# A change to a kernel

A Trainium2 kernel in raw Bass. Each change is traced through the code before it is run; then its result is given, and at the end why.

## The inputs

From the reference program:

~~~python
D_MODEL = 1024
BATCH = 1
SEQ = 256
DEPTH = 2
DEC_BATCH = 8
DEC_SEQ = 1
PAST_LEN = 2048
PAGE_SIZE = 128
RWKV_HEADS = 8
RWKV_HEAD_DIM = 64
RWKV_WIDTH = RWKV_HEADS * RWKV_HEAD_DIM
DECAY_LORA = 64
ICLR_LORA = 64
GATE_LORA = 128
GN_EPS = 64e-5
MLA_HEADS = 8
QK_NOPE_DIM = 64
QK_ROPE_DIM = 32
V_HEAD_DIM = 64
MLA_WIDTH = MLA_HEADS * V_HEAD_DIM
Q_LORA = 256
KV_LORA = 128
ROPE_THETA = 10000.0
MLA_SCALE = (QK_NOPE_DIM + QK_ROPE_DIM) ** -0.5
Q_BLOCK = 128
RWKV_PROJ = 3 * RWKV_WIDTH + DECAY_LORA + ICLR_LORA + GATE_LORA
MLA_PROJ = Q_LORA + KV_LORA + QK_ROPE_DIM
IN_PROJ = RWKV_PROJ + MLA_PROJ
MIX_WIDTH = RWKV_WIDTH + MLA_WIDTH
N_MEM = 256
MEM_HEADS = 4
MEM_HEAD_DIM = D_MODEL // MEM_HEADS
D_FF = 2816
RMS_EPS = 1e-6
kernel_name = 'hymba_rwkv7_mla_macaron_step'
~~~

The reference program's inputs, by name, type and shape:

~~~text
x_prompt: float32 [1, 256, 1024]
x_sample: float32 [8, 1, 1024]
cache_ckv: float32 [2, 160, 128, 128]
cache_krope: float32 [2, 160, 128, 32]
state_wkv: float32 [2, 8, 8, 64, 64]
state_shift: float32 [2, 8, 1792]
cache_mem_k: float32 [2, 8, 256, 4, 256]
cache_mem_v: float32 [2, 8, 256, 4, 256]
page_table: int32 [8, 16]
mem_prompt: float32 [1, 256, 1024]
norm_ffn1: float32 [2, 1024]
ffn1_w_gate: float32 [2, 1024, 2816]
ffn1_w_up: float32 [2, 1024, 2816]
ffn1_w_down: float32 [2, 2816, 1024]
norm_mix: float32 [2, 1024]
w_in: float32 [2, 1024, 2208]
shift_mu: float32 [2, 1792]
rwkv_w0: float32 [2, 512]
rwkv_w_up: float32 [2, 64, 512]
rwkv_a0: float32 [2, 512]
rwkv_a_up: float32 [2, 64, 512]
rwkv_g_up: float32 [2, 128, 512]
rwkv_k_k: float32 [2, 512]
rwkv_k_a: float32 [2, 512]
rwkv_r_k: float32 [2, 8, 64]
rwkv_gn_w: float32 [2, 512]
rwkv_gn_b: float32 [2, 512]
mla_q_norm: float32 [2, 256]
mla_w_uq: float32 [2, 256, 768]
mla_kv_norm: float32 [2, 128]
mla_w_uk: float32 [2, 128, 8, 64]
mla_w_uv: float32 [2, 128, 8, 64]
w_out: float32 [2, 1024, 1024]
norm_cross: float32 [2, 1024]
norm_mem: float32 [2, 1024]
mem_w_q: float32 [2, 1024, 1024]
mem_w_k: float32 [2, 1024, 1024]
mem_w_v: float32 [2, 1024, 1024]
mem_w_o: float32 [2, 1024, 1024]
norm_ffn2: float32 [2, 1024]
ffn2_w_gate: float32 [2, 1024, 2816]
ffn2_w_up: float32 [2, 1024, 2816]
ffn2_w_down: float32 [2, 2816, 1024]
norm_final: float32 [1024]
~~~

## The kernel

This version passes the check below. Parts that the changes do not touch are left out, as marked.

~~~python
from contextlib import ExitStack
import numpy as np
import concourse.bass as bass
from concourse import mybir
ALU = mybir.AluOpType
ACT = mybir.ActivationFunctionType
AX = mybir.AxisListType
F32 = mybir.dt.float32
I32 = mybir.dt.int32
P = 128
DEPTH, D, SEQ, NS = 2, 1024, 256, 8
NT = SEQ + NS
KD = D // P
FF = 2816
KF = FF // P
HT = NT // 2
KH = KD // 2
PAIRS = KD // 2
PARTS = (4, 4, 3)
NU, NC3 = KF, 3 * PAIRS
# ... lines 21 to 29 left out
CHUNK = 64
LEVELS = 6
MH, MD, NM = 4, 256, 256
MLA_SCALE = (NOPE + ROPE) ** -0.5
MEM_SCALE = MD ** -0.5
# ... lines 35 to 37 left out
VEC = {}
# ... lines 39 to 42 left out
NV = sum(t for _, t in VEC.values())
# ... lines 44 to 48 left out
NC_ = sum(t for _, t in CON.values())
# ... lines 50 to 66 left out
UNITS = [(0, 0, 4), (0, 4, 4)] + [(1, h, 2) for h in range(0, H, 2)]
class Signal:
    def __init__(self, name, sem, total, where, unit):
        self.name, self.sem, self.unit, self.where = name, sem, unit, where
        self.base, self.per = total
        self.count = {"before": 0, "layer": 0, "after": 0}
    def by(self, instruction, times=1):
        instruction.then_inc(self.sem, self.unit)
        self.count[self.where["phase"]] += times
    def grant(self, engine):
        engine.sem_inc(self.sem, self.unit)
        self.count["before"] += 1
    def at(self, k):
        phase = self.where["phase"]
        if phase == "before":
            return self.sem, self.unit * k
        if phase == "after":
            return self.sem, self.unit * (self.base + DEPTH * self.per + k)
        return self.sem, self.where["layer"] * (self.unit * self.per) + (k + self.base) * self.unit
class Milestone:
    def __init__(self, shared, places):
        self.shared, self.known, self.places = shared, places, []
    def by(self, instruction):
        self.shared.by(instruction)
        self.places.append(self.shared.count["layer"])
    def at(self, k):
        places = self.places if len(self.places) >= k else self.known
        return self.shared.at(places[k - 1] if places else 1)
# ... lines 95 to 105 left out
class Chain:
    def __init__(self, engine, done):
        self.engine, self.done = engine, done
    def __call__(self, instruction, signal=None):
        signal = signal or self.done
        signal.by(instruction)
        events = len(signal.places) if isinstance(signal, Milestone) else signal.count[signal.where["phase"]]
        self.engine.wait_ge(*signal.at(events))
class Region:
    def __init__(self, tensor, start, end):
        self.tensor, self.at, self.end = tensor, start, end
# ... lines 117 to 126 left out
def build(nc, t, totals):
    ctx = ExitStack()
    where = {"phase": "before", "layer": 0}
    signals, milestones = {}, {}
    def signal(name):
        if name in MILESTONE_OF:
            if name not in milestones:
                milestones[name] = Milestone(signal(MILESTONE_OF[name]), totals.get(name, []))
            return milestones[name]
        if name not in signals:
            unit = 16 if "loaded" in name or "spread" in name or "stored" in name else 1
            signals[name] = Signal(name, ctx.enter_context(nc.semaphore(name)), totals.get(name, (0, 0)), where, unit)
        return signals[name]
    def sbuf(name, shape, dtype=F32):
        return ctx.enter_context(nc.sbuf_tensor(name, shape, dtype))
    with ctx:
        ctx.enter_context(nc.allow_non_contiguous_dma("small strided pieces"))
        bank = [ctx.enter_context(nc.psum_tensor(f"bank{i}", [P, 512], F32)) for i in range(8)]
        con = sbuf("con", [P, NC_])
        vectors = sbuf("vectors", [P, DEPTH * NV + KD])
        vec = sbuf("vec", [P, NV])
        ones = sbuf("ones", [P, P])
        xT = sbuf("xT", [P, KD, NT])
        hT = sbuf("hT", [P, KD, NT])
        sq = sbuf("sq", [P, KD, NT])
        rstd = sbuf("rstd", [P, NT])
# ... lines 153 to 158 left out
        spare = sbuf("spare", [P, 1])
        page_table = sbuf("page_table", [1, NS * JS], I32)
        ARENA = 25140
        arena = sbuf("arena", [P, ARENA])
# ... lines 163 to 168 left out
        def v(name, k=0):
            at, _ = VEC[name]
# ... lines 171 to 176 left out
        squares, mem_squares, mem_r = sq[:, 2, :], sq[:, 3, :], sq[:, 4, 0:NM]
        r = Region(arena, 0, ARENA)
        hidden = r.take(KF, NT)
        silu = r.take(2, NT)
        hidden_t = r.take(KF // 2, 4, HT)
        sums = [r.take(3, KH * P) for _ in range(2)]
# ... lines 183 to 209 left out
        h_t = r.take(4, KH, HT)
# ... lines 211 to 257 left out
        kk = r.take(NJ, NT)
# ... lines 259 to 273 left out
        gate, bonus = w1, small[:, 0:NJ * NT].rearrange("p (j t) -> p j t", j=NJ)
# ... lines 275 to 285 left out
        def load_page(engine, loaded, layer, b, j, at, times=1):
# ... lines 287 to 303 left out
        unit_slots = far_units + [ring_a[:, u].rearrange("p g k n -> p (g k n)") for u in range(2)]
        down_all = ring_b[:].rearrange("p u k n -> p (u k n)")
        down_at = [4 * P * sum(PARTS[:c]) for c in range(4)]
        down_slots = [down_all[:, down_at[c]:down_at[c + 1]] for c in range(3)]
        product = [(bank[3 * u], bank[3 * u + 1], bank[3 * u + 2]) for u in range(2)]
        scratch = sq[:, 3:KD, :].rearrange("p k n -> p (k n)")
        left = [scratch[:, 660 * u:660 * u + 2 * HT] for u in range(2)]
        right = [scratch[:, 660 * u + 2 * HT:660 * u + 660] for u in range(2)]
        first_product, crossed = scratch[:, 660:660 + HT], scratch[:, 660 + HT:660 + 3 * HT]
        def quarter(slot, i, j):
            n = slot.shape[1] // 4
            return slot[:, n * (2 * i + j):n * (2 * i + j) + n]
        def tile_of(part, k):
            return part[:, P * k:P * k + P]
        def halves(ap):
            return ap[:, 0:HT], ap[:, HT:NT]
# ... lines 320 to 328 left out
        def mm(out, lhsT, rhs, start=True, stop=True):
            return nc.tensor.matmul(out, lhsT, rhs, start=start, stop=stop)
# ... lines 331 to 333 left out
        def wait_apart(engine, *waits):
            for s, value in waits:
                engine.wait_ge(s, value)
            if engine.engine in kept:
                engine.reg_alu(kept[engine.engine], kept[engine.engine], 16 * 3, ALU.bitwise_and)
# ... lines 339 to 344 stand in the diff
        @block.sync
        def _(sp):
            where["phase"] = "before"
            loaded = signal("inputs_loaded")
# ... lines 349 to 357 stand in the diff
                with sp.Fori(0, NU // 4) as i:
                    for n in range(4):
                        sp.wait_ge(*signal("unit_used").at(NU * f - 1 + 4 * i + n))
                        signal(f"unit_loaded{n}").by(sp.dma_start(
                            unit_slots[n], gu[layer, 4 * i + n + 2].rearrange("p g k n -> p (g k n)")), NU // 4)
                sp.wait_ge(loaded.sem, 16 * 3)
                for m in range(PAIRS):
                    for n in range(3):
                        sp.wait_ge(*signal("part_used").at(NC3 * f + max(0, 3 * (m - 1) + n + 1)))
# ... lines 367 to 378 left out
            def blocks(layer):
                for n in range(C_BLOCKS):
                    if n == C_OUT:
                        for b in range(2, NS):
                            sp.wait_ge(*(signal("pv_ready").at(b - 3) if b > 3 else signal("proj_ready").at(18)))
                            sp.sem_inc(signal("record_free").sem, 1)
                            _, numbers = nc.values_load_multi_w_load_instructions(
# ... lines 386 to 389 left out
                        sp.wait_ge(*signal("pv_ready").at(7))
                        sp.sem_inc(signal("record_free").sem, 1)
                    if n != C_EARLY:
                        m, slot, _ = place(n)
                        sp.wait_ge(*(used(m - C_SLOTS) if m >= C_SLOTS else signal("cross_ready").at(0)))
                        signal(f"block_loaded{slot}").by(
                            sp.dma_start(ring_c[:, slot], t["blocks"][layer, n]))
                    if n == C_OUT + 1:
                        sp.wait_ge(*signal("operands_ready").at(2))
                        for b in range(2):
                            signal(f"mem_k_loaded{b}").by(
                                sp.dma_start(mem_slot(b), t["mem_k"][layer, b].rearrange("p a b -> p (a b)")))
            where["phase"] = "layer"
            with sp.Fori(0, DEPTH) as layer:
                where["layer"] = layer
# ... lines 405 to 410 stand in the diff
                sp.wait_ge(*signal(name).at(done))
                signal("y_stored").by(sp.dma_start(t["y"][:, a:b, :], hT[:, a:b, :]))
            sp.wait_ge(*signal("y_stored").at(3))
        @block.gpsimd
        def _(pool):
# ... lines 416 to 421 stand in the diff
                where["layer"] = layer
                wait_apart(pool, signal("mix_added").at(0),
                           signal("cross_added").at(0))
                wait_apart(pool, signal("unit_used").at(3))
# ... lines 426 to 433 left out
                for b in range(2, NS):
# ... lines 435 to 437 left out
                    _, numbers = nc.values_load_multi_w_load_instructions(
# ... lines 439 to 463 left out
                wait_apart(pool, (signal("constants_loaded").sem, 16))
# ... lines 465 to 509 left out
            for k in range(5, KD):
                signal("final_share").by(nc.gpsimd.tensor_tensor(hT[:, k, :], hT[:, k, :], rstd[:], ALU.mult))
        @block.tensor
# ... lines 513 to 518 stand in the diff
            def ffn(f):
                def multiply(out, weights, operands, start=True, stop=True, ready=None):
                    for k, rhs in enumerate(operands):
                        for name, at in (ready or {}).get(k, ()):
                            pe.wait_ge(*signal(name).at(at))
                        last = nc.tensor.matmul(out, tile_of(weights, k), rhs, start=start and k == 0,
                                                stop=stop and k == len(operands) - 1, skip_group_check=True)
                    return last
                def h_half(j, half):
# ... lines 528 to 570 stand in the diff
                    d = 3 * m + c
                    s3, s2, s4 = (sums[(e + c) % 2][:, kind, 0:PARTS[c] * P] for kind in range(3))
                    first, last = c == 0, c == 2
# ... lines 574 to 578 left out
                    pe.wait_ge(*signal(f"down_loaded{c}").at(PAIRS * f + m + 1))
                    pe.wait_ge(*signal("hidden_ready").at(NU * f + 2 * (qs[-1] + 1)))
                    multiply(x[:, 0:HT], quarter(w, 0, 0), h(0, 0), first, last)
                    pe.wait_ge(*signal("part_sums_begun").at(NC3 * f + d + 1))
                    multiply(y[:, 0:HT], quarter(w, 1, 0), ht(0), first, last)
                    multiply(x[:, HT:2 * HT], quarter(w, 0, 1), h(1, 0), False, last)
                    pe.wait_ge(*signal("part_sums_ready").at(NC3 * f + d + 1))
                    multiply(x[:, 2 * HT:3 * HT], s2, ht(2), False, last)
# ... lines 587 to 601 stand in the diff
                        if e:
                            pe.wait_ge(*signal("unit_read").at(NU * f + NU))
                        pe.wait_ge(*signal("pair_read").at(PAIRS * f + 2 * i + e - 1))
                        for c in range(3):
                            part(2 * i + e, e, c, PAIRS // 2)
            def block_of(n):
# ... lines 608 to 610 left out
                _, slot, k = place(n)
                pe.wait_ge(*signal(f"block_loaded{slot}").at(k))
                return ring_c[:, slot, :]
            def project(first, tile, n, rhs, ready, width=NT, h=None):
# ... lines 615 to 618 left out
                for k in range(KD):
                    if h is not None and tile == 0:
                        pe.wait_ge(*signal("h_ready").at(h + k + 1))
# ... lines 622 to 624 left out
            def gate(n):
# ... lines 626 to 642 left out
            def mixing():
                pe.wait_ge(signal("constants_loaded").sem, 16)
                pe.wait_ge(*signal("pair_read").at(PAIRS - 1))
                w = block_of(C_IN).rearrange("p (u k n) -> p u k n", u=2, k=KD)
                for ks in (range(0, 6), range(6, KD)):
                    for n in range(2):
                        for k in ks:
                            if n == 0:
                                pe.wait_ge(*signal("h_ready").at(k + 1))
                            last = nc.tensor.matmul(bank[n][:, 0:NT], w[:, n, k, :], hT[:, k, :], start=k == 0,
# ... lines 653 to 660 stand in the diff
                    project(C_IN, n, n % 4, hT, "proj_ready")
                    if n == 5:
                        pe.wait_ge(*signal("mla_sq_ready").at(2))
# ... lines 664 to 719 left out
            def attention():
                def prompt_scores(u):
                    qt, h0, nh = UNITS[u]
# ... lines 723 to 737 left out
                def prompt_values(u):
# ... lines 739 to 745 left out
                    else:
                        two = rhs.rearrange("p (h k q) -> p h k q", h=2, k=2)
# ... lines 748 to 1066 left out
            def cross():
                for n in range(KD):
                    if n >= 4:
                        pe.wait_ge(*signal("mq_out").at(n - 3))
                    if n == 5:
                        pe.wait_ge(*signal("squares_added").at(2 * KD))
                        sum_squares(memory=True)
                    project(C_Q, n, n % 4, hx, "mq_ready", h=KD)
                    if n == 0:
                        pe.wait_ge(*signal("squares_added").at(KD))
# ... lines 1077 to 1172 left out
                for n in range(KD):
                    if n >= 4:
                        pe.wait_ge(*signal("cross_added").at(n - 3))
# ... lines 1176 to 1186 left out
                rwkv()
                mix_out()
                cross()
                ffn(1)
# ... lines 1191 to 1197 stand in the diff
            def run(out, in_, func=ACT.Copy, done=None, **more):
                chain(nc.scalar.activation(out, in_, func, **more), signal(done) if done else None)
            def root(ap):
                k = signal("root_ready").count[where["phase"]] + 1
                act.wait_ge(*signal("inverse_ready").at(k))
                run(ap, ap, ACT.Sqrt, "root_ready")
            def root_of_norm(width=NT):
                run(spare[:, 0:1], spare[:, 0:1], ACT.Sqrt)
                root(rstd[:, 0:width])
            def ffn(f):
                def copies(u, n, which, times=1):
                    a, c, bd = product[u]
                    for k, out, in_ in ((1, left[u][:, 0:HT], a[:, 0:HT]), (2, right[u][:, 2 * HT:3 * HT], c[:, 0:HT]),
                                        (3, left[u][:, HT:2 * HT], a[:, 0:HT]), (4, right[u][:, 0:2 * HT], bd[:, 0:2 * HT])):
                        if k in which:
                            act.wait_ge(*signal(f"product{k}_ready").at(NU * f + n + 1))
                            signal(f"copied{k}").by(nc.scalar.activation(out, in_, ACT.Copy), times)
# ... lines 1215 to 1234 stand in the diff
                    ACT.Square, "mla_sq_ready")
                run(sq[:, QT, :], ckv, ACT.Square, "mla_sq_ready")
                root(mla_r[:, 0, :])
                root(mla_r[:, 1, :])
# ... lines 1239 to 1276 left out
                def latents(u):
                    qt, h0, nh = UNITS[u]
# ... lines 1279 to 1294 left out
                def gate_rows(first):
                    act.wait_ge(*signal("gate_up").at(first // 2 + 1))
# ... lines 1297 to 1330 left out
            def rwkv():
# ... lines 1332 to 1334 left out
                def tokens(first, n):
                    for e in range(first, first + n):
                        act.wait_ge(*signal("tok_turned").at(e + 1))
                        if e < 8:
                            T, kind, b = turns[e]
# ... lines 1340 to 1376 left out
            def cross():
                root_of_norm()
                root(mem_r)
                def rows(n):
                    return m_rows[:, 2 * n:2 * n + 2, :].rearrange("p b m -> p (b m)")
                def exponentials(u):
                    act.wait_ge(*signal("m_max_ready").at(u + 1))
                    for i in range(2):
                        cols = slice(i * NM, i * NM + NM)
                        run(m_prob[:, u, cols], bank[SCORE_BANKS[u]][:, cols], ACT.Exp, "m_exp_ready" if i else None,
                            scale=MEM_SCALE, bias=m_st[:, 2 + u, i:i + 1], accum_out=m_st[:, 6, 2 * u + i:2 * u + i + 1])
# ... lines 1388 to 1418 left out
                for k in range(KD):
                    act.wait_ge(*signal("mo_ready").at(k + 1))
                    run(o[:, k, 0:SEQ], bank[SCORE_BANKS[k % 4]][:, 0:SEQ], done="mo_out")
                    if k >= 4:
                        n = k - 4
                        act.wait_ge(*signal("mo_turned").at(n + 1))
                        for b in range(2):
                            run(o[:, :, SEQ + 2 * n + b].rearrange("p (h t) -> p t h", t=2),
                                bank[(2, 3, 6, 7)[n]][:, 256 * b:256 * b + 256].rearrange(
# ... lines 1428 to 1438 stand in the diff
                where["layer"] = layer
                ffn(0)
                root_of_norm()
# ... lines 1442 to 1448 left out
        def _(dve):
# ... lines 1450 to 1452 left out
            def tt(out, a, b, op, done=None):
                chain(nc.vector.tensor_tensor(out, a, b, op), out_of(done))
# ... lines 1455 to 1469 left out
            def over(ap, *shape):
                return ap.rearrange("p (o n) -> p o n", o=1).broadcast_to(list(shape))
# ... lines 1472 to 1479 left out
            def stats(n, out, width=NT, into=6):
                dve.wait_ge(*signal("sumsq_ready").at(n))
                ts(out, bank[into][:, 0:width], 1.0 / D, ALU.mult, RMS_EPS, ALU.add)
                root_of_inverse(out)
            def add_square(src, into, part):
# ... lines 1485 to 1550 stand in the diff
                    dve.wait_ge(*signal("first_copied").at(PAIRS * f + m + 1))
                    tt(y[:, 0:NT].rearrange("p (a t) -> p a t", a=2), over(first_product, P, 2, HT),
                       one[:, HT:3 * HT].rearrange("p (a t) -> p a t", a=2), ALU.add)
                    tt(crossed.rearrange("p (a t) -> p a t", a=2), over(y[:, HT:NT], P, 2, HT),
                       two[:, 0:2 * HT].rearrange("p (a t) -> p a t", a=2), ALU.add)
                    tt(y[:, HT:3 * HT], crossed, three[:, 0:2 * HT], ALU.add)
                    tt(y[:, 3 * HT:4 * HT], crossed[:, HT:2 * HT], two[:, 0:HT], ALU.add, "pair_read")
# ... lines 1558 to 1602 stand in the diff
                add_pair(PAIRS - 1)
            def mixing():
                dve.wait_ge(signal("constants_loaded").sem, 16)
# ... lines 1606 to 1655 left out
                def sums(j):
# ... lines 1657 to 1672 left out
                for g in range(4):
                    rows = slice(32 * g, 32 * g + 32)
# ... lines 1675 to 1677 left out
                def row_maxima(u):
                    qt, _, nh = UNITS[u]
# ... lines 1680 to 1691 left out
                def normalise(u):
                    qt, _, nh = UNITS[u]
# ... lines 1694 to 1826 left out
            def rwkv():
# ... lines 1828 to 1861 left out
                def begin(T):
                    dve.wait_ge(*signal("at_ready").at(T + 1))
                    for o in range(2):
                        tt(X[T][:, NJ * o:NJ * o + NJ, :], bank[4 * T + 2 + o][:, 0:256].rearrange("p (j n) -> p j n", j=NJ),
                           over(c("neg0"), P, NJ, CHUNK), ALU.mult, "at_out" if o else None)
                    tt(X[T], X[T], over(c("eye"), P, H, CHUNK), ALU.add, "x_out")
# ... lines 1868 to 1894 left out
                for n in range(4):
                    T, cc = n // 2, n % 2
                    rows = slice(CHUNK * cc, CHUNK * cc + CHUNK)
# ... lines 1898 to 1933 left out
            def cross():
# ... lines 1935 to 1937 left out
                for n in range(KD):
# ... lines 1939 to 1943 left out
                    if n == 4:
                        dve.wait_ge(*signal("sumsq_ready").at(4))
# ... lines 1946 to 1980 left out
                clear(squares)
                for n in range(KD):
                    dve.wait_ge(*signal("cross_ready").at(n + 1))
# ... lines 1984 to 1992 stand in the diff
            chain(nc.vector.memset(ones[:], 1.0), signal("ones_ready"))
            dve.wait_ge(*signal("inputs_loaded").at(3))
# ... lines 1995 to 2026 stand in the diff
            where["phase"] = "after"
            stats(1, rstd[:])
            for k in range(KD):
# ... lines 2030 to 2033 left out
def lay_out_constants():
    con = np.zeros((P, NC_), np.float32)
    def put(name, a):
        at, n = CON[name]
# ... lines 2038 to 2071 left out
def kernel(**inputs):
# ... lines 2073 to 2076 left out
    def cols(w, n):
        _, k, m = w.shape
        return w.reshape(L, k // P, P, m // n, n).transpose(0, 3, 2, 1, 4)
    def rows(v):
        return v.reshape(L, -1, P).transpose(0, 2, 1)
    arrays = {"constants": lay_out_constants()}
    for f in ("ffn1", "ffn2"):
        arrays[f"{f}_gu"] = np.stack([cols(a[f"{f}_w_gate"], P), cols(a[f"{f}_w_up"], P)], 3)
        down = cols(a[f"{f}_w_down"], P).reshape(L, PAIRS, 2, P, KF // 2, 2, P).transpose(0, 1, 3, 2, 5, 4, 6)
        ends = np.cumsum((0,) + PARTS)
        arrays[f"{f}_down"] = np.concatenate(
            [down[..., ends[c]:ends[c + 1], :].reshape(L, PAIRS, P, -1) for c in range(3)], 3)
    w_in = a["w_in"]
    q0 = RW * P
    w_in = np.concatenate([w_in[:, :, q0:q0 + QT * P + CL]] + [w_in[:, :, q0 + QT * P + CL:]] * 4
                          + [w_in[:, :, j * P:j * P + P] for j in MIXED], 2)
    def pairs(w):
        t = cols(w, P)
        return t.reshape(L, t.shape[1] // 2, 2, P, KD, P).transpose(0, 1, 3, 2, 4, 5).reshape(L, -1, P, 2 * D)
# ... lines 2096 to 2118 left out
    arrays = {k: np.ascontiguousarray(v) for k, v in arrays.items()}
# ... lines 2120 to 2123 left out
    for _ in range(2):
# ... lines 2125 to 2141 left out
    return tuple(np.ascontiguousarray(o) for o in out)
~~~

## The check

Each version is built for the chip and then run in the instruction-level simulator with its race detector on. The run must end, and the outputs must be finite and agree with the reference within bounds. A version can fail by a data race, a semaphore race, a deadlock, NaN or inf, wrong values, a read of memory that it has not written, or a refusal by the build. The simulator fills memory that was never written with NaN and refuses most reads of bytes that still belong to an earlier tile.

## Change 1, to the kernel above

~~~diff
--- before.py
+++ after.py
@@ -339,6 +339,11 @@
         def keep_register(engine):
             kept[engine.engine] = engine.alloc_register("kept")
             engine.reg_mov(kept[engine.engine], 16 * 3)
+        def stage(engine, layer, name):
+            again = engine.alloc_register(name)
+            engine.reg_mov(again, 0)
+            engine.reg_alu(again, again, layer, ALU.add)
+            where["layer"] = engine.snap(again, min_val=0, max_val=DEPTH - 1)
         def use_register(engine):
             engine.wait_ge(signal("inputs_loaded").sem, engine.snap(kept[engine.engine]))
         block = ctx.enter_context(nc.Block())
@@ -349,9 +354,13 @@
             loaded.by(sp.dma_start(vectors[:], t["vectors"]))
             loaded.by(sp.dma_start(xT[:], t["x"]))
             loaded.by(sp.dma_start(page_table[:], t["page_table"]))
+            def load_first(layer):
+                signal("unit_loaded2").by(sp.dma_start(
+                    unit_slots[2], t["ffn1_gu"][layer, 0].rearrange("p g k n -> p (g k n)")))
+            load_first(0)
             def ffn(f, layer):
                 gu, down = t[f"ffn{f + 1}_gu"], t[f"ffn{f + 1}_down"]
-                for n in range(2):
+                for n in range(1 - f, 2):
                     sp.wait_ge(*signal("unit_used").at(NU * f))
                     signal(f"unit_loaded{2 + n}").by(sp.dma_start(
                         unit_slots[2 + n], gu[layer, n].rearrange("p g k n -> p (g k n)")))
@@ -405,6 +414,8 @@
                 ffn(0, layer)
                 blocks(layer)
                 ffn(1, layer)
+                sp.wait_ge(*signal("unit_used").at(2 * NU))
+                load_first(1 - layer)
             sp.sem_inc(signal("record_free").sem, 1)
             where["phase"] = "after"
             for name, done, a, b in (("final_ready", 3, 0, 3), ("final_share", 3, 5, 8), ("final_ready", 5, 3, 5)):
@@ -416,6 +427,9 @@
             chain = Chain(pool, signal("pool_step"))
             stored = signal("stored")
             where["phase"] = "before"
+            pool.wait_ge(*signal("unit_loaded2").at(1))
+            pool.wait_ge(*signal("product1_ready").at(1))
+            signal("constants_loaded").by(pool.dma_start(con[:], t["constants"]))
             where["phase"] = "layer"
             keep_register(pool)
             with pool.Fori(0, DEPTH) as layer:
@@ -513,6 +527,10 @@
         def _(pe):
             def sum_squares(into=6, memory=False):
                 signal("sumsq_ready").by(mm(bank[into][:, 0:NT], ones[:], mem_squares if memory else squares))
+            def sum_rows(into=6):
+                for n, rows in enumerate((squares, sq[:, 0, :], sq[:, 1, :])):
+                    last = mm(bank[into][:, 0:NT], ones[:], rows, n == 0, n == 2)
+                signal("sumsq_ready").by(last)
             def keep_warm(times, n=7):
                 for _ in range(times):
                     mm(bank[n][:, 0:NT], ones[:], con[:, 0:NT])
@@ -528,43 +546,67 @@
                     return [halves(hT[:, KH * j + k, :])[half] for k in range(KH)]
                 def h_sum(kind):
                     return [h_t[:, kind, k, :] for k in range(KH)]
-                def unit(slot, u, n, loads, times=1, first=False):
+                def unit(slot, u, n, loads, times=1):
                     a, c, bd = product[u]
                     w = unit_slots[slot]
                     s3, s2, s4 = (sums[u][:, kind, :] for kind in range(3))
-                    h0, t0 = 24 if f else 0, KD if f else 0
-                    pe.wait_ge(*signal(f"unit_loaded{slot}").at(loads))
-                    if not first:
-                        pe.wait_ge(*signal("unit_read").at(NU * f + n - 1))
-                    signal("product1_ready").by(multiply(a[:, 0:HT], quarter(w, 0, 0), h_half(0, 0),
-                                         ready={k: [("h_ready", h0 + k + 1 - KD)] for k in range(KH)} if first == 1 else None),
-                                times)
-                    pe.wait_ge(*signal("unit_sums_begun").at(NU * f + n + 1))
-                    if first == 1 and f:
+                    at = NU * f + n + 1
+                    def p1(ready=None):
+                        pe.wait_ge(*signal(f"unit_loaded{slot}").at(loads))
+                        signal("product1_ready").by(multiply(a[:, 0:HT], quarter(w, 0, 0), h_half(0, 0), ready=ready), times)
+                    def p5(ready=None):
+                        pe.wait_ge(*signal("unit_sums_begun").at(at))
+                        signal("product2_ready").by(multiply(c[:, 0:HT], quarter(w, 1, 0), h_sum(0), ready=ready), times)
+                    def p2(ready=None):
+                        multiply(bd[:, 0:HT], quarter(w, 0, 1), h_half(1, 0), ready=ready)
+                    def p6():
+                        pe.wait_ge(*signal("unit_sums_ready").at(at))
+                        pe.wait_ge(*signal("copied1").at(at))
+                        signal("product3_ready").by(multiply(a[:, 0:HT], s2, h_sum(2), start=False), times)
+                    def p4():
+                        signal("product4_ready").by(multiply(bd[:, HT:NT], quarter(w, 1, 1), h_sum(3)), times)
+                    def p3():
+                        pe.wait_ge(*signal("copied2").at(at))
+                        signal("product5_ready").by(multiply(c[:, 0:HT], s4, h_half(1, 1), start=False), times)
+                    def p7():
+                        pe.wait_ge(*signal("copied3").at(at))
+                        signal("unit_used").by(multiply(a[:, 0:HT], s3, h_sum(1), start=False), times)
+                    return p1, p5, p2, p6, p4, p3, p7
+                def begin():
+                    h0, t0 = 24 if f else 0, 4 if f else 0
+                    one = unit(2, 0, 0, (NU // 4 + 1) * f)
+                    two = unit(3, 1, 1, (NU // 4 + 1) * f + 1)
+                    if f:
+                        pe.wait_ge(*signal("cross_added").at(5))
+                    else:
+                        pe.wait_ge(*signal("pair_read").at(-1))
+                    p1, p5, p2, p6, p4, p3, p7 = one
+                    p1({k: [("h_ready", h0 + k + 1 - KD)] for k in range(KH)})
+                    if f:
                         pe.wait_ge(*signal("cross_added").at(6))
-                    signal("product2_ready").by(multiply(c[:, 0:HT], quarter(w, 1, 0), h_sum(0),
-                                         ready={k: [("t_ready", t0 + k + 1 - KD)] for k in range(KH)} if first == 1 else None),
-                                times)
-                    if first == 1:
-                        for k in range(KH, KD):
-                            pe.wait_ge(*signal("h_ready").at(h0 + k + 1 - KD))
-                    last = multiply(bd[:, 0:HT], quarter(w, 0, 1), h_half(1, 0))
-                    if first == 1:
-                        for k in range(KH, KD):
-                            pe.wait_ge(*signal("t_ready").at(t0 + k + 1 - KD))
-                    pe.wait_ge(*signal("unit_sums_ready").at(NU * f + n + 1))
-                    pe.wait_ge(*signal("copied2").at(NU * f + n + 1))
-                    signal("product3_ready").by(multiply(a[:, 0:HT], s2, h_sum(2), start=False), times)
-                    if first == 1:
-                        if f:
-                            pe.wait_ge(*signal("squares_added").at(3 * KD))
-                        else:
-                            pe.wait_ge(*signal("part_added").at(0))
+                    p5({k: [("t_ready", t0 + k // 2 + 1 - 4)] for k in (0, 2)})
+                    if f:
+                        pe.wait_ge(*signal("cross_added").at(8))
+                    else:
+                        pe.wait_ge(*signal("pair_read").at(0))
+                    two[0]()
+                    p2({k: [("h_ready", h0 + KH + k + 1 - KD)] for k in range(KH)})
+                    pe.wait_ge(*signal("unit_sums_ready").at(NU * f + 1))
+                    p3()
+                    if f:
+                        pe.wait_ge(*signal("squares_added").at(3 * KD))
                         sum_squares()
-                    signal("product4_ready").by(multiply(bd[:, HT:NT], quarter(w, 1, 1), h_sum(3)), times)
-                    signal("product5_ready").by(multiply(c[:, 0:HT], s4, h_half(1, 1), start=False), times)
-                    pe.wait_ge(*signal("copied3").at(NU * f + n + 1))
-                    signal("unit_used").by(multiply(a[:, 0:HT], s3, h_sum(1), start=False), times)
+                    else:
+                        pe.wait_ge(*signal("part_added").at(0))
+                        pe.wait_ge(*signal("last_squared").at(0))
+                        sum_rows()
+                    for k in range(2):
+                        pe.wait_ge(*signal("t_ready").at(t0 + k - 1))
+                    p6()
+                    p4()
+                    p7()
+                    for product_of in two[1:]:
+                        product_of()
                 def part(m, e, c, times):
                     x, y, z = product[e]
                     w = down_slots[c]
@@ -587,15 +629,13 @@
                     multiply(y[:, HT:2 * HT], s3, ht(1), False, last)
                     multiply(z[:, 0:HT], s4, h(1, 1), first, last)
                     signal("part_used").by(multiply(z[:, HT:2 * HT], quarter(w, 1, 1), ht(3), False, last), times)
-                if f:
-                    pe.wait_ge(*signal("cross_added").at(5))
-                else:
-                    pe.wait_ge(*signal("pair_read").at(-1))
-                for n in range(2):
-                    unit(2 + n, n, n, (NU // 4 + 1) * f + 1, first=n + 1)
+                begin()
                 with pe.Fori(0, NU // 4) as i:
                     for n in range(4):
-                        unit(n, n % 2, 4 * i + n + 2, (NU // 4 + n // 2) * f + i + 1 + n // 2, NU // 4)
+                        pe.wait_ge(*signal("unit_read").at(NU * f + 4 * i + n + 1))
+                        for product_of in unit(n, n % 2, 4 * i + n + 2,
+                                               (NU // 4 + n // 2) * f + i + 1, NU // 4):
+                            product_of()
                 wait_apart(pe, signal("unit_read").at(NU * f + NU - 1))
                 with pe.Fori(0, PAIRS // 2) as i:
                     for e in range(2):
@@ -653,8 +693,9 @@
                                                     stop=k == KD - 1, skip_group_check=True)
                         if ks.stop == KD:
                             signal("proj_ready").by(last)
-                pe.wait_ge(*signal("part_added").at(PAIRS))
-                sum_squares()
+                pe.wait_ge(*signal("part_added").at(PAIRS - 1))
+                pe.wait_ge(*signal("last_squared").at(1))
+                sum_rows()
                 for n in range(2, 18):
                     if n >= 4:
                         pe.wait_ge(*signal("proj_out").at(n - 3))
@@ -1191,7 +1232,8 @@
             use_register(pe)
             where["phase"] = "after"
             pe.wait_ge(*signal("part_added").at(0))
-            sum_squares()
+            pe.wait_ge(*signal("last_squared").at(0))
+            sum_rows()
         @block.scalar
         def _(act):
             chain = Chain(act, signal("act_step"))
@@ -1215,20 +1257,27 @@
                 def gated(u, n, times=1):
                     act.wait_ge(*signal("gate_scaled").at(NU * f + n + 1))
                     signal("silu_ready").by(nc.scalar.activation(silu[:, u, :], silu[:, u, :], ACT.Silu), times)
-                copies(0, 0, (1, 2))
-                root_of_norm()
-                copies(0, 0, (3, 4))
+                run(spare[:, 0:1], spare[:, 0:1], ACT.Sqrt)
+                copies(0, 0, (1, 2, 3, 4))
+                root(rstd[:, 0:NT])
+                run(spare[:, 0:1], spare[:, 0:1], ACT.Silu)
+                copies(1, 1, (1,))
                 gated(0, 0)
-                copies(1, 1, (1, 2, 3, 4))
-                gated(1, 1)
+                copies(1, 1, (2, 3, 4))
+                wait_apart(act, signal("product4_ready").at(NU * f + 2))
                 with act.Fori(0, NU // 4) as i:
                     for n in range(4):
-                        copies(n % 2, 4 * i + n + 2, (1, 2, 3, 4), NU // 4)
-                        gated(n % 2, 4 * i + n + 2, NU // 4)
+                        copies(n % 2, 4 * i + n + 2, (1,), NU // 4)
+                        gated((n + 1) % 2, 4 * i + n + 1, NU // 4)
+                        copies(n % 2, 4 * i + n + 2, (2, 3, 4), NU // 4)
+                gated(1, NU - 1)
                 for m in range(PAIRS):
                     act.wait_ge(*signal("part_used").at(NC3 * f + 3 * m + 3))
                     act.wait_ge(*signal("pair_read").at(PAIRS * f + m))
                     signal("first_copied").by(nc.scalar.activation(first_product, product[m % 2][0][:, 0:HT], ACT.Copy))
+                act.wait_ge(*signal("last_added").at(f + 1))
+                signal("last_squared").by(nc.scalar.activation(
+                    sq[:, 0:2, :].rearrange("p a n -> p (a n)"), xT[:, KD - 2:KD, :].rearrange("p a n -> p (a n)"), ACT.Square))
             def mixing():
                 act.wait_ge(*signal("proj_out").at(3))
                 run(sq[:, 0:QT, :].rearrange("p a b -> p (a b)"), cq.rearrange("p a b -> p (a b)"),
@@ -1428,11 +1477,11 @@
                                     "p (t h x) -> p t h x", t=2, h=MH)[:, :, :, 0], done="mo_out" if b else None)
             where["phase"] = "before"
             act.wait_ge(*signal("inputs_loaded").at(3))
+            for k in range(KH, KD):
+                run(hT[:, k, :], xT[:, k, :], ACT.Copy, "h_scaled", scale=vectors[:, k:k + 1])
             run(sq[:].rearrange("p k n -> p (k n)"), xT[:].rearrange("p k n -> p (k n)"), ACT.Square, "x_squared")
             act.wait_ge(*signal("ones_ready").at(1))
             run(spare[:], ones[:, 0:1])
-            act.wait_ge(*signal("unit_loaded2").at(1))
-            signal("constants_loaded").by(act.dma_start(con[:], t["constants"]))
             act.wait_ge(*signal("part_added").at(1))
             where["phase"] = "layer"
             with act.Fori(0, DEPTH) as layer:
@@ -1485,66 +1534,62 @@
                 n = src.shape[-1]
                 tt(sq[:, part, 0:n], src, src, ALU.mult)
                 tt(into[:, 0:n], into[:, 0:n], sq[:, part, 0:n], ALU.add, "squares_added")
-            class Looped:
-                def __init__(self, per=0, i=0, times=1):
-                    self.base, self.per, self.i, self.times, self.n = signal("dve_step").count["layer"], per, i, times, 0
-                def __call__(self, out, x, y, op, done=None, at=None):
-                    self.n += done is None
-                    signal(done or "dve_step").by(nc.vector.tensor_tensor(out, x, y, op), self.times)
-                    dve.wait_ge(*(signal(done).at(at) if done else
-                                  signal("dve_step").at(self.base + self.per * self.i + self.n)))
-            def weight_sums(w, s, what, at, run):
+            def weight_sums(w, s, what):
                 s3, s2, s4 = s
-                run(s3, quarter(w, 0, 0), quarter(w, 1, 0), ALU.subtract)
-                run(quarter(w, 1, 0), quarter(w, 1, 0), quarter(w, 1, 1), ALU.add, f"{what}_sums_begun", at)
-                run(s2, quarter(w, 1, 0), quarter(w, 0, 0), ALU.subtract)
-                run(s4, quarter(w, 0, 1), s2, ALU.subtract, f"{what}_sums_ready", at)
-            def unit_sums(f, n, slot, u, loads, run):
-                dve.wait_ge(*signal(f"unit_loaded{slot}").at(loads))
+                tt(s3, quarter(w, 0, 0), quarter(w, 1, 0), ALU.subtract)
+                tt(quarter(w, 1, 0), quarter(w, 1, 0), quarter(w, 1, 1), ALU.add, f"{what}_sums_begun")
+                tt(s2, quarter(w, 1, 0), quarter(w, 0, 0), ALU.subtract)
+                tt(s4, quarter(w, 0, 1), s2, ALU.subtract, f"{what}_sums_ready")
+            def unit_sums(f, n):
+                slot, u = (n + 2) % 4, n % 2
+                loads = (NU // 4 + 1) * f + (n + 2) // 4 if slot > 1 else NU // 4 * f + (n + 2) // 4
+                dve.wait_ge(*signal(f"unit_loaded{slot}").at(loads + (slot == 3)))
                 dve.wait_ge(*signal("unit_used").at(NU * f + n - 1))
-                weight_sums(unit_slots[slot], [sums[u][:, kind, :] for kind in range(3)], "unit", NU * f + n + 1, run)
-            def token_sums(k, what, of, done):
-                kk = k % KH
-                lo, hi = halves(what[:, k, :])
-                t1, t3, t2, t4 = (of[:, kind, kk, :] for kind in range(4))
-                if k < KH:
+                weight_sums(unit_slots[slot], [sums[u][:, kind, :] for kind in range(3)], "unit")
+            def token_sums(m, what, of, done):
+                ks = slice(2 * (m % 2), 2 * (m % 2) + 2)
+                lo, hi = what[:, 2 * m:2 * m + 2, 0:HT], what[:, 2 * m:2 * m + 2, HT:NT]
+                t1, t3, t2, t4 = (of[:, kind, ks, :] for kind in range(4))
+                if m < 2:
                     tt(t1, hi, lo, ALU.subtract, done)
                 else:
-                    tt(t3, hi, what[:, kk, HT:NT], ALU.subtract)
+                    tt(t3, hi, what[:, ks, HT:NT], ALU.subtract)
                     tt(t2, hi, t1, ALU.subtract)
                     tt(t4, lo, t2, ALU.subtract, done)
             def ffn(f, gain):
-                def part_sums(d, run):
+                def part_sums(d):
                     c = d % 3
                     if d < 2:
                         dve.wait_ge(*signal("unit_used").at(NU * f + NU - 1 + d))
                     else:
                         dve.wait_ge(*signal("part_used").at(NC3 * f + d - 1))
                     dve.wait_ge(*signal(f"down_loaded{c}").at(PAIRS * f + d // 3 + 1))
-                    weight_sums(down_slots[c], [sums[d % 2][:, kind, 0:PARTS[c] * P] for kind in range(3)],
-                                "part", NC3 * f + d + 1, run)
-                def joined(u, n, q, run):
+                    weight_sums(down_slots[c], [sums[d % 2][:, kind, 0:PARTS[c] * P] for kind in range(3)], "part")
+                def joined(n):
+                    u, q = n % 2, n // 2
                     a, c, bd = product[u]
                     at = NU * f + n + 1
-                    gate, up = silu[:, u, :], hidden[:, 2 * q + u, :]
+                    gate, up = silu[:, u, :], hidden[:, n, :]
                     dve.wait_ge(*signal("copied4").at(at))
-                    run(gate[:, 0:HT], left[u][:, 0:HT], right[u][:, 0:HT], ALU.add)
+                    tt(gate[:, 0:HT], left[u][:, 0:HT], right[u][:, 0:HT], ALU.add)
                     dve.wait_ge(*signal("product5_ready").at(at))
-                    run(gate[:, HT:NT], left[u][:, HT:NT], c[:, 0:HT], ALU.add)
-                    run(gate, gate, rstd[:], ALU.mult, "gate_scaled", at)
+                    tt(gate[:, HT:NT], left[u][:, HT:NT], c[:, 0:HT], ALU.add)
+                    tt(gate, gate, rstd[:], ALU.mult, "gate_scaled")
                     dve.wait_ge(*signal("unit_used").at(at))
-                    run(up.rearrange("p (a t) -> p a t", a=2), right[u][:, HT:3 * HT].rearrange("p (a t) -> p a t", a=2),
-                        over(a[:, 0:HT], P, 2, HT), ALU.add, "unit_read", at)
+                    tt(up.rearrange("p (a t) -> p a t", a=2), right[u][:, HT:3 * HT].rearrange("p (a t) -> p a t", a=2),
+                       over(a[:, 0:HT], P, 2, HT), ALU.add, "unit_read")
                     dve.wait_ge(*signal("silu_ready").at(at))
-                    run(up, up, gate, ALU.mult)
+                    tt(up, up, gate, ALU.mult)
                     lo, hi = halves(up)
-                    t1, t3, t2, t4 = (hidden_t[:, q, kind, :] for kind in range(4))
+                    t1, t4 = hidden_t[:, q, 0, :], hidden_t[:, q, 3, :]
                     if u == 0:
-                        run(t1, hi, lo, ALU.subtract, "hidden_ready", at)
+                        tt(t1, hi, lo, ALU.subtract, "hidden_ready")
                     else:
-                        run(t3, hi, hidden[:, 2 * q, HT:NT], ALU.subtract)
-                        run(t2, hi, t1, ALU.subtract)
-                        run(t4, lo, t2, ALU.subtract, "hidden_ready", at)
+                        start = 2 * q * NT + HT
+                        apart = KF * NT + 2 * NT + 4 * q * HT - start
+                        both = arena[:, start:start + 2 * apart].rearrange("p (a n) -> p a n", a=2)[:, :, 0:HT]
+                        tt(hidden_t[:, q, 1:3, :], over(hi, P, 2, HT), both, ALU.subtract)
+                        tt(t4, lo, hidden_t[:, q, 2, :], ALU.subtract, "hidden_ready")
                 y = sq[:, 0:2, :].rearrange("p a n -> p (a n)")
                 def join_pair(m):
                     one, two, three = product[m % 2]
@@ -1558,45 +1603,39 @@
                 def add_pair(m):
                     rows = y.rearrange("p (a n) -> p a n", a=2)
                     stt(rows, rows, 0.5, over(rstd[:], P, 2, NT), ALU.mult, ALU.mult)
-                    tt(xT[:, 2 * m:2 * m + 2, :], xT[:, 2 * m:2 * m + 2, :], rows, ALU.add)
+                    tt(xT[:, 2 * m:2 * m + 2, :], xT[:, 2 * m:2 * m + 2, :], rows, ALU.add,
+                       "last_added" if m == PAIRS - 1 else None)
                     for n in (2 * m, 2 * m + 1):
                         ts(hT[:, n, :], xT[:, n, :], gain(n), ALU.mult, done="h_ready")
-                    tt(rows, xT[:, 2 * m:2 * m + 2, :], xT[:, 2 * m:2 * m + 2, :], ALU.mult)
-                    tt(squares, squares, rows[:, 0, :], ALU.add)
-                    tt(squares, squares, rows[:, 1, :], ALU.add, "part_added")
+                    if m < PAIRS - 1:
+                        tt(rows, xT[:, 2 * m:2 * m + 2, :], xT[:, 2 * m:2 * m + 2, :], ALU.mult)
+                        tt(squares, squares, rows[:, 0, :], ALU.add)
+                        tt(squares, squares, rows[:, 1, :], ALU.add, "part_added")
                     if f:
-                        for n in (2 * m, 2 * m + 1):
-                            token_sums(n, hT, h_t, "t_ready")
-                plain = Looped()
-                if f == 0:
-                    unit_sums(f, 0, 2, 0, 1, plain)
+                        token_sums(m, hT, h_t, "t_ready")
+                unit_sums(f, 1)
                 rooted = signal("root_ready").at(signal("inverse_ready").count["layer"] + 1)
                 dve.wait_ge(*signal("sumsq_ready").at(4 * f + 1))
                 ts(rstd[:], bank[6][:, 0:NT], 1.0 / D, ALU.mult, RMS_EPS, ALU.add)
                 chain(nc.vector.reciprocal(rstd[:], rstd[:]), signal("inverse_ready"))
-                plain = Looped()
-                unit_sums(f, 1, 3, 1, (NU // 4 + 1) * f + 1, plain)
                 dve.wait_ge(*rooted)
-                joined(0, 0, 0, plain)
-                wait_apart(dve, signal("hidden_ready").at(NU * f + 1))
-                with dve.Fori(0, NU // 4) as i:
-                    looped = Looped(24, i, NU // 4)
-                    for n in range(4):
-                        unit_sums(f, 4 * i + n + 2, n, n % 2, (NU // 4 + n // 2) * f + i + 1 + n // 2, looped)
-                        joined((n + 1) % 2, 4 * i + n + 1, 2 * i + (n + 1) // 2, looped)
-                assert looped.n == looped.per
-                plain = Looped()
-                part_sums(0, plain)
-                joined(1, NU - 1, KF // 2 - 1, plain)
+                joined(0)
+                for n in range(2, NU):
+                    unit_sums(f, n)
+                    joined(n - 1)
+                part_sums(0)
+                joined(NU - 1)
                 clear(squares)
                 for d in range(NC3):
-                    plain = Looped()
                     m = d // 3 - 1
                     if d % 3 == 0 and d:
                         join_pair(m)
-                        plain = Looped()
                     if d < NC3 - 1:
-                        part_sums(d + 1, plain)
+                        part_sums(d + 1)
+                    elif f:
+                        dve.wait_ge(*signal("unit_loaded2").at(2 * (NU // 4 + 1)))
+                        dve.wait_ge(*signal("part_used").at(NC3 * f + d))
+                        weight_sums(unit_slots[2], [sums[0][:, kind, :] for kind in range(3)], "unit")
                     if d % 3 == 0 and d:
                         add_pair(m)
                 join_pair(PAIRS - 1)
@@ -1984,9 +2023,10 @@
                     tt(xT[:, n, :], xT[:, n, :], bank[n % 4][:, 0:NT], ALU.add, "cross_added")
                     ts(hT[:, n, :], xT[:, n, :], v("ffn2", n), ALU.mult, done="h_ready")
                     add_square(xT[:, n, :], squares, n % 2)
-                    token_sums(n, hT, h_t, "t_ready")
+                    if n % 2:
+                        token_sums(n // 2, hT, h_t, "t_ready")
                     if n == 6:
-                        unit_sums(1, 0, 2, 0, NU // 4 + 2, Looped())
+                        unit_sums(1, 0)
             where["phase"] = "before"
             for n in range(6):
                 clear(bank[n][:])
@@ -1995,32 +2035,43 @@
             keep_register(dve)
             for name in ['pair_read'] * 2 + ['mix_added', 'cross_added']:
                 signal(name).grant(dve)
-            for k in range(KD):
+            for k in range(KH):
                 ts(hT[:, k, :], xT[:, k, :], vectors[:, k:k + 1], ALU.mult, done="h_ready")
-                if k == KH - 1:
-                    tt(h_t[:, 0], hT[:, 0:KH, HT:NT], hT[:, 0:KH, 0:HT], ALU.subtract, "t_ready")
-                    for _ in range(KH - 1):
-                        signal("t_ready").grant(dve)
+            tt(h_t[:, 0], hT[:, 0:KH, HT:NT], hT[:, 0:KH, 0:HT], ALU.subtract, "t_ready")
+            signal("t_ready").grant(dve)
+            dve.wait_ge(*signal("unit_loaded2").at(1))
+            s3, s2, s4 = (sums[0][:, kind, :] for kind in range(3))
+            w = unit_slots[2]
+            tt(s3, quarter(w, 0, 0), quarter(w, 1, 0), ALU.subtract)
+            tt(quarter(w, 1, 0), quarter(w, 1, 0), quarter(w, 1, 1), ALU.add, "unit_sums_begun")
+            dve.wait_ge(*signal("h_scaled").at(KH))
+            for _ in range(KH):
+                signal("h_ready").grant(dve)
             tt(h_t[:, 1], hT[:, KH:KD, HT:NT], hT[:, 0:KH, HT:NT], ALU.subtract)
             tt(h_t[:, 2], hT[:, KH:KD, HT:NT], h_t[:, 0], ALU.subtract)
             tt(h_t[:, 3], hT[:, KH:KD, 0:HT], h_t[:, 2], ALU.subtract, "t_ready")
-            for _ in range(KH - 1):
-                signal("t_ready").grant(dve)
+            signal("t_ready").grant(dve)
+            tt(s2, quarter(w, 1, 0), quarter(w, 0, 0), ALU.subtract)
+            tt(s4, quarter(w, 0, 1), s2, ALU.subtract, "unit_sums_ready")
             dve.wait_ge(*signal("x_squared").at(1))
-            tt(sq[:, 4:6, :], sq[:, 4:6, :], sq[:, 6:8, :], ALU.add)
-            tt(sq[:, 0:2, :], sq[:, 0:2, :], sq[:, 2:4, :], ALU.add)
             tt(sq[:, 0:2, :], sq[:, 0:2, :], sq[:, 4:6, :], ALU.add)
-            tt(squares, sq[:, 0, :], sq[:, 1, :], ALU.add)
+            tt(sq[:, 2:4, :], sq[:, 2:4, :], sq[:, 6:8, :], ALU.add)
+            tt(squares, sq[:, 2, :], sq[:, 3, :], ALU.add)
             signal("part_added").grant(dve)
+            signal("last_squared").grant(dve)
             where["phase"] = "layer"
             with dve.Fori(0, DEPTH) as layer:
                 where["layer"] = layer
                 copy(vec[:], vectors[:, bass.ds(layer * NV, NV)])
                 copy(next_gain[:], vectors[:, bass.ds(layer * NV + NV, KD)])
                 ffn(0, lambda k: v("mix", k))
+                stage(dve, layer, "layer_mixing")
                 mixing()
+                stage(dve, layer, "layer_rwkv")
                 rwkv()
+                stage(dve, layer, "layer_cross")
                 cross()
+                stage(dve, layer, "layer_ffn2")
                 dve.wait_ge(*signal("stored").at(7))
                 ffn(1, lambda k: next_gain[:, k:k + 1])
             use_register(dve)
~~~

### Trace

1. Hunks in order.
- `stage`: a register copy of `layer` on DVE, which sets `where["layer"]`.
- SP: `load_first(0)` puts unit 0 into `unit_slots[2]` (`unit_loaded2`) in phase "before". `ffn` loads `range(1 - f, 2)`. The end of each layer reloads slot 2.
- Pool: loads `con` after `unit_loaded2` and `product1_ready`.
- PE: `sum_rows` (bank 6, `sq` rows 0, 1, 2); `unit` split into p1, p5, p2, p6, p4, p3, p7; `begin`; new load counts in the loop; `sum_rows` in mixing and at the end.
- ACT: copies reordered, silu delayed by one unit, `last_squared`, `h_scaled`; `con` load removed.
- DVE: `Looped` gone, units unrolled, paired token sums, fused `hidden_t` differences, unit 0's sums done in "before" and at the end of `ffn(1)`, `stage` calls, new prologue.

2. `unit_loaded2` counts. Before: 1 (`load_first(0)`). Per layer: 5 in f=0, then 1+5 in f=1, then 1, giving 12. `at(k)` adds `self.base` = 1. PE `unit(2, 0, 0, (NU // 4 + 1) * f)`: f=0 asks for 1, f=1 asks for 7 = 1+5+1. In the loop, n=2, i=0, f=0 asks for i+1+1 = 2, the second load. The DVE tail waits `at(12)` = 13 = 1+12 in layer 0. All agree.

3. `unit_loaded3` has base 0, as only `load_first` loads in "before" and it uses slot 2. Load 1 is unit 1; unit 5 is load 2. The PE loop passes `(NU // 4 + n // 2) * f + i + 1`, so at n=3, i=0 it asks for 1, a value already met. DVE adds `(slot == 3)`; PE does not. Does p1 of unit 5 read slot 3 during its load? Its other wait is `unit_read` at 5, set by `joined(3)`, which DVE issues before `unit_sums(5)`. The answer depends on what PE waited for in unit 4, so it stays open until step 5.

4. `unit_sums_begun` and `unit_sums_ready`. The prologue now has `tt(quarter(w, 1, 0), ..., ALU.add, "unit_sums_begun")` and `tt(s4, ..., "unit_sums_ready")` in phase "before". Could these names be milestones, without a base? The old `Looped` called `signal(done).by(..., self.times)` on them, and `Milestone.by(self, instruction)` takes no second argument, so both are plain `Signal`s. Does a `tt` in "before" count in the base? `t_ready` has two `tt` calls and two grants there, and PE subtracts 4; so it does. Base is 1.
- Layer 0, f=0, DVE: `unit_sums(1)`, then n = 2..21, which is 21 increments. Unit n's sums bring the semaphore to n+1.
- PE: `at = NU * f + n + 1`, used in `signal("unit_sums_begun").at(at)`. With base 1 that is a wait for n+2, the sums of unit n+1.

5. First trips with the wait of n+2. Unit 0 p5 needs 2: `unit_sums(1)`, which needs `unit_loaded3` 1 and `unit_used` 0; met. Unit 1 p5 needs 3: `unit_sums(2)`, issued after `joined(0)`. That needs unit 0's p7 and `silu_ready` 1; ACT's `gated(0, 0)` follows `copies(1, 1, (1,))`, and `two[0]()` is already issued; met. Unit 4 p5 needs 6, the sums of unit 5, and DVE issues these only after `unit_loaded3` 2. So PE passes unit 4 only after unit 5's load has landed, and p1 of unit 5 is ordered after it. The question of step 3 closes by this accidental extra wait, and likewise at units 9, 13, 17 and 21.

6. Middle trip, unit 10: p5 needs 12, `unit_sums(11)`. DVE reaches it after `joined(9)`. That needs `silu_ready` 10, which ACT's `gated` gives after `copies(..., 10, (1,))`, on `product1_ready` 11 from p1 of unit 10. `unit_sums(11)` itself needs `unit_used` 10. No cycle.

7. Last trip, f=0, i=4, n=3: unit 21, `at` = 22, wait value 23. Increments so far: 1 + 21 = 22. Who gives the 23rd? After `unit_sums(21)` DVE runs `joined(20)`, then `part_sums(0)`, which increments `part_sums_begun` and not this name, then `joined(21)`. That waits `signal("copied4").at(22)`. ACT's copy 4 of unit 21 waits `product4_ready` 22, from p4 of unit 21, which PE issues after p5. The next `unit_sums_begun` increment is `unit_sums(1, 0)` in `cross`, behind `joined(21)` on the same engine. PE waits on DVE, DVE on ACT, ACT on PE. Can another engine raise it? Only DVE's `weight_sums` and its prologue name it in the printed code, and the diff grants no such signal.

8. Remaining places, up to that point. `last_squared`: base 1 from the grant, one per f; PE asks for `at(0)` in f=0, met. `part_added`: base 1, `at(0)` met. `t_ready` in `begin`: f=0, `t0 + k // 2 + 1 - 4` gives totals 1 and 2, then 3 and 4; met. `h_ready`: DVE grants 4 after `h_scaled` at 4; totals up to 8, met.

9. Bank writes: p6 waits `copied1`, p3 waits `copied2`, p7 waits `copied3`, each before writing the bank part that was read. The copy of `bd` follows p4. `sum_rows` uses bank 6, while products use banks 0 to 5. ScalarE and VectorE may read and write PSUM by the Trainium skill's PSUM page, each VectorE instruction here takes at most one tensor input from PSUM, and the operands are float32, so the operands are legal. `con` on Pool is SBUF, reached by DMA.

10. The prologue's squares: ACT writes all of `sq`, DVE waits `x_squared`, leaves rows 0 and 1 as partial sums and adds rows 2 and 3 into row 2; ACT waits `part_added` before the first copy into `left`. Closed. The fused `hidden_t` view: `start` is `hidden`'s row 2q second half, `apart` lands on `hidden_t[q, 0]`; operands are `hi - hi_prev` and `hi - t1`, as before.

11. Weighing. The slot-3 count is a fault on its own but is masked by the shifted sums wait. The shifted wait has no producer for unit 21 of the first feed-forward in the first layer, on every schedule: the semaphore stops at 22 and PE asks for 23. Forecast: the run stops there with PE, DVE and ACT waiting on each other.

Verdict before the run: it deadlocks (chance of passing: 5 in 100).

### Result

The version deadlocked.

~~~text
DeadlockException: Deadlock detected!
simulate(): machine quiescent with 41 timeline(s) still parked — deadlock:
  core 0 I-12292: parked on SemWait { wait: SyncWait { sync_type: semaphore, id: 106, ant_name: Some("part_used"), wait_mode: sem_ge_reg, wait_value: None, wait_reg: Some("SP_tmp_155") }, receive_overhead_ns: 0 }
  core 0 I-1596: parked on SemWait { wait: SyncWait { sync_type: semaphore, id: 137, ant_name: Some("vector_milestones"), wait_mode: sem_ge_reg, wait_value: None, wait_reg: Some("Pool_tmp_1592") }, receive_overhead_ns: 8 }
  core 0 I-2429: parked on SemWait { wait: SyncWait { sync_type: semaphore, id: 176, ant_name: Some("unit_sums_begun"), wait_mode: sem_ge_reg, wait_value: None, wait_reg: Some("PE_tmp_2426") }, receive_overhead_ns: 29 }
  core 0 I-6228: parked on SemWait { wait: SyncWait { sync_type: semaphore, id: 177, ant_name: Some("product2_ready"), wait_mode: sem_ge_reg, wait_value: None, wait_reg: Some("Activation_tmp_6221") }, receive_overhead_ns: 8 }
[cut]
~~~

## Trying a fix

Steps 4 and 7 found it: PE's parked `unit_sums_begun` wait is the 23 against 22, and ACT's `product2_ready` wait follows from it. The message is cut and resolves no register values. `unit_sums_ready` slips alike; step 3's unmasked slot-3 count needs mending too.

~~~diff
--- before.py
+++ after.py
@@ -556,10 +556,10 @@
                         signal("product1_ready").by(multiply(a[:, 0:HT], quarter(w, 0, 0), h_half(0, 0), ready=ready), times)
                     def p5(ready=None):
-                        pe.wait_ge(*signal("unit_sums_begun").at(at))
+                        pe.wait_ge(*signal("unit_sums_begun").at(at - 1))
                         signal("product2_ready").by(multiply(c[:, 0:HT], quarter(w, 1, 0), h_sum(0), ready=ready), times)
                     def p2(ready=None):
                         multiply(bd[:, 0:HT], quarter(w, 0, 1), h_half(1, 0), ready=ready)
                     def p6():
-                        pe.wait_ge(*signal("unit_sums_ready").at(at))
+                        pe.wait_ge(*signal("unit_sums_ready").at(at - 1))
                         pe.wait_ge(*signal("copied1").at(at))
                         signal("product3_ready").by(multiply(a[:, 0:HT], s2, h_sum(2), start=False), times)
@@ -592,5 +592,5 @@
                     two[0]()
                     p2({k: [("h_ready", h0 + KH + k + 1 - KD)] for k in range(KH)})
-                    pe.wait_ge(*signal("unit_sums_ready").at(NU * f + 1))
+                    pe.wait_ge(*signal("unit_sums_ready").at(NU * f))
                     p3()
                     if f:
@@ -635,5 +635,5 @@
                         pe.wait_ge(*signal("unit_read").at(NU * f + 4 * i + n + 1))
                         for product_of in unit(n, n % 2, 4 * i + n + 2,
-                                               (NU // 4 + n // 2) * f + i + 1, NU // 4):
+                                               (NU // 4 + n // 2) * f + i + 1 + n // 3, NU // 4):
                             product_of()
                 wait_apart(pe, signal("unit_read").at(NU * f + NU - 1))
~~~

With base 1, unit n of layer 0 now waits for n + 1 sums in the first feed-forward and 23 + n in the second, exactly what DVE has given; 44 per layer keeps layer 1 aligned. Unit 5 now asks for load 2 of slot 3, so dropping the accidental wait exposes no read during a load. The risk is a later fault, in mixing or the layer-end preload, that the deadlock hid. Chance of passing: 83 in 100.

The patched version passed the check.

The run confirms the four edits together; the patched version was not run on a chip, and no run tested the wait shift apart from `+ n // 3`. The patch cures the fault: each wait now asks for its own unit's sums, and the change keeps its early sums and preload. It gives up no overlap; only the accidental wait for the next unit's sums goes.

## Why change 1 failed

`Signal.at` adds the count of phase "before", so a producer moved there lowers every later argument by one. Earlier, unit 0's sums were made in the layer, with base 0. Slot 3 gained no early load, so its count must stay.

A chip would hang too (not run): DVE's next increment stands behind `joined(NU - 1)`, and the Trainium skill's page on debugging hangs lists unsatisfiable semaphore waits as a cause.

The trace in hindsight. The forecast was right. Steps 4 and 7 decided it.

Step 3 is false in "`unit_read` at 5, set by `joined(3)`": `NU * f + 4 * i + n + 1` with i=0, n=3 is 4, and `joined(3)` is the fourth increment.

Step 10's view rests on the left-out `Region.take`.

To carry over. When a change moves a counted increment into the "before" phase of a signal whose `at` adds that phase's count, recompute every wait on it, and compare the last trip's wait with the total increments its producer can have made by then.
